# A change to a kernel

A Trainium2 kernel in Tile. Each change is traced through the code before it is run; then its result is given, and at the end why.

## The inputs

From the reference program:

~~~python
D_MODEL = 1024
BATCH = 1
SEQ = 256
DEPTH = 2
A_HEADS = 4
A_DK = 64
A_DV = 64
B_HEADS = 8
B_GROUPS = 2
B_HPG = B_HEADS // B_GROUPS
B_DH = 64
C_HEADS = 4
C_DH = 64
MIX_WIDTH = A_HEADS * A_DV + B_HEADS * B_DH + C_HEADS * C_DH
D_FF = 4 * D_MODEL
ROPE_THETA = 500000.0
ROT_DIM = B_DH // 4
EPS = 1e-6
NEG_BIG = -1e30
POS_BIG = 1e30
TINY = 1e-30
HGRN_CHUNK = 64
CMP_BLOCK = 32
CMP_STRIDE = 16
CMP_HIDDEN = 128
SEL_BLOCK = 64
SEL_TOPK = 16
WINDOW = 512
NSA_QBLOCK = 64
FOX_QBLOCK = 128
IN_SPLIT = (
    A_HEADS * A_DK, A_HEADS * A_DK, A_HEADS * A_DV, A_HEADS * A_DV,
    B_HEADS * B_DH,
    B_GROUPS * B_DH, B_GROUPS * B_DH,
    B_GROUPS * B_DH, B_GROUPS * B_DH,
    B_GROUPS * B_DH, B_GROUPS * B_DH,
    3 * B_HEADS,
    C_HEADS * C_DH, C_HEADS * C_DH, C_HEADS * C_DH, C_HEADS,
)
IN_WIDTH = sum(IN_SPLIT)
kernel_name = "hybrid_hgrn2_nsa_fox_block"
_drawn_inputs = setup_inputs
def setup_inputs(seed: int = 0) -> dict:
    key = jax.random.key(seed)
    ks = jax.random.split(key, 17)
    def nrm(k, shape, scale):
        return jax.random.normal(k, shape, jnp.float32) * scale
    return {
        'x': nrm(ks[0], (BATCH, SEQ, D_MODEL), 1.0),
        'norm1_g': 1.0 + nrm(ks[1], (DEPTH, D_MODEL), 0.02),
        'w_in': nrm(ks[2], (DEPTH, D_MODEL, IN_WIDTH), D_MODEL ** -0.5),
        'hgrn_lb_logits': nrm(ks[3], (DEPTH, A_HEADS * A_DK), 0.1),
        'hgrn_onorm_g': 1.0 + nrm(ks[4], (DEPTH, A_DV), 0.02),
        'nsa_qn_g': 1.0 + nrm(ks[5], (DEPTH, B_DH), 0.02),
        'nsa_kn_g': 1.0 + nrm(ks[6], (DEPTH, B_DH), 0.02),
        'nsa_cmp_pos': nrm(ks[7], (DEPTH, 2, CMP_BLOCK, B_DH), 0.02),
        'nsa_cmp_w1': nrm(ks[8], (DEPTH, 2, CMP_BLOCK * B_DH, CMP_HIDDEN), (CMP_BLOCK * B_DH) ** -0.5),
        'nsa_cmp_w2': nrm(ks[9], (DEPTH, 2, CMP_HIDDEN, B_DH), CMP_HIDDEN ** -0.5),
        'fox_qn_g': 1.0 + nrm(ks[10], (DEPTH, C_DH), 0.02),
        'fox_kn_g': 1.0 + nrm(ks[11], (DEPTH, C_DH), 0.02),
        'fox_fb': 2.0 + nrm(ks[12], (DEPTH, C_HEADS), 0.1),
        'w_o': nrm(ks[13], (DEPTH, MIX_WIDTH, D_MODEL), MIX_WIDTH ** -0.5),
        'norm2_g': 1.0 + nrm(ks[14], (DEPTH, D_MODEL), 0.02),
        'w_up': nrm(ks[15], (DEPTH, D_MODEL, D_FF), D_MODEL ** -0.5),
        'w_down': nrm(ks[16], (DEPTH, D_FF, D_MODEL), D_FF ** -0.5),
    }
def setup_inputs(seed=0):
    import zlib
    import numpy as np
    out = dict(_drawn_inputs(seed))
    spreads = {}
    factors = {'norm1_g': 2.723,
     'hgrn_lb_logits': 4.158,
     'hgrn_onorm_g': 7.522,
     'nsa_qn_g': 8.0,
     'nsa_kn_g': 8.0,
     'nsa_cmp_pos': 8.0,
     'fox_qn_g': 8.0,
     'fox_kn_g': 8.0,
     'fox_fb': 54.576,
     'norm2_g': 5.049}
    for name, (base, spread) in spreads.items():
        noise = np.random.default_rng([zlib.crc32(name.encode()), seed]).standard_normal(out[name].shape)
        drawn = base * np.exp(spread * noise) if base else spread * noise
        out[name] = jnp.asarray(drawn.astype(out[name].dtype))
    for name, factor in factors.items():
        out[name] = (out[name] * factor).astype(out[name].dtype)
    return out
~~~

## The kernel

This version passes the check below. Parts that the changes do not touch are left out, as marked.

~~~python
import math
from contextlib import ExitStack
import numpy as np
import concourse.bass as bass
import concourse.tile as tile
from concourse import mybir
from concourse._compat import with_exitstack
F32 = mybir.dt.float32
F32R = mybir.dt.float32r
U8 = mybir.dt.uint8
AF = mybir.ActivationFunctionType
ALU = mybir.AluOpType
AX = mybir.AxisListType
PSUM = bass.MemoryType.PSUM
P = 128
S = 256
D = 1024
KT = D // P
FF = 4096
DEPTH = 2
DH = 64
EPS = 1e-6
TINY = 1e-30
NEG = -1e30
NCMP = 15
CLAMP = -80.0
THETA = 500000.0
COL = dict(aq=0, af=256, ai=512, ag=768, bq=1024, bkc=1536, bvc=1664, bks=1792, bvs=1920,
           bkw=2048, bvw=2176, bg=2304, cq=2328, ck=2584, cv=2840, cf=3096, end=3100)
CHUNKS = [
# ... lines 31 to 37 left out
    ("q1", [(1280, 1536)]),
    ("vg", [(1920, 2048), (2176, 2304), (2304, 2328), (3096, 3100)]),
    ("cq", [(2328, 2584)]),
    ("ck", [(2584, 2840)]),
    ("cv", [(2840, 3096)]),
]
FIRST = ("cv", "kk", "q0")
ORDER = ("+ag", "+af", "+cmp", "+aq", "kk", "af", "aq", "cmp", "t0", "+vg", "q0", "t1", "t2", "t3", "vg", "b2",
         "b1", "w0", "t4", "w1", "cv", "+ai", "w2", "w3", "ai", "t5", "kc", "b0", "+q1", "q1", "cb0", "t6", "b3",
         "cb1", "pb0", "forget", "a_out", "+ck", "+cq", "ck", "pb1", "cq", "b4", "b5", "b6", "c0", "pb2", "b7",
         "pb3", "c1", "wo0", "pc0", "wo1", "c3", "wo2", "c2", "pc1", "wo3")
WO_LAST = (0, 1, 2, 3)
WBUFS = (5, 6, 5)
SCALE_ACT = (1, 3, 4, 5)
CHUNK_N = {n: sum(b - a for a, b in c) for n, c in CHUNKS}
CHUNK_OFF = {}
_o = 0
for _n, _c in CHUNKS:
    CHUNK_OFF[_n] = _o
    _o += KT * CHUNK_N[_n]
WIN_COLS = _o
C_ID = 0
C_MASK = C_ID + P
C_KCM = C_MASK + 3 * P
C_ROPE = C_KCM + 32
C_ROPEC = C_ROPE + 64
C_BONE = C_ROPEC + 32
C_NEGU = C_BONE + 2
C_HM = C_NEGU + 2 * P
C_CCM = C_HM
C_ONE = C_CCM + 2
C_END = C_ONE + P
V_BQG = 0
V_BKG = 1
V_CQG = 2
V_CKG = 3
V_POS = 4
# ... lines 75 to 77 left out
V_ON = V_BK16 + 16
V_FB = V_ON + 1
V_LB = V_FB + 4
V_G2 = V_LB + 4
V_G1 = V_G2 + KT
V_END = V_G1 + KT
def const_table():
    c = np.zeros((P, C_END + 320), np.float32)
    r = np.arange(P)
    c[:, C_ID:C_ID + P] = np.eye(P)
    c[:, C_MASK + P:C_MASK + 2 * P] = np.where(r[None, :] <= r[:, None], 0.0, NEG)
    n = np.arange(16)
# ... lines 90 to 92 left out
    inv = np.power(np.float32(THETA), -np.arange(0, 16, 2, dtype=np.float32) / np.float32(16)).astype(np.float32)
    def cs(pos):
        a = pos.astype(np.float32)[:, None] * inv[None, :]
        co, si = np.cos(a).astype(np.float32), np.sin(a).astype(np.float32)
        return np.concatenate([co, co, si, si], axis=1)
    for t in range(2):
        c[:, C_ROPE + 32 * t:C_ROPE + 32 * t + 32] = cs(t * P + r)
    for g in range(2):
        c[32 * g:32 * g + NCMP, C_ROPEC:C_ROPEC + 32] = cs(np.arange(NCMP) * 16 + 31)
    c[:64, C_BONE] = 1.0
    c[64:, C_BONE + 1] = 1.0
# ... lines 104 to 110 left out
    c[:, C_CCM] = np.where(r % 32 == 1, -1.0, 0.0)
    c[:, C_ONE:C_ONE + P] = 1.0
    return c
@with_exitstack
def tile_block(ctx: ExitStack, tc: tile.TileContext, x_in, win, wo, wup, wdn, w1, vec, cst, out, dbg=None):
    nc = tc.nc
    V, A, G, PE = nc.vector, nc.scalar, nc.gpsimd, nc.tensor
    dbg = dbg or (lambda name, ap: None)
    A.add_instruction(mybir.InstLoadActFuncSet(
        name=nc.get_next_instruction_name(), act_func_set_id=6, ins=[], outs=[]))
    cpool = ctx.enter_context(tc.tile_pool(name="cpool", bufs=1))
    wpool = ctx.enter_context(tc.tile_pool(name="wpool", bufs=1))
    apool = ctx.enter_context(tc.tile_pool(name="apool", bufs=1))
    pp = ctx.enter_context(tc.tile_pool(name="psum", bufs=1, space=PSUM))
    cnt = [0]
    after = [None]
    last_exp = [None]
    def act_exp(*a, **k):
        if after[0] is None:
            r = A.activation(*a, **k)
        else:
            with tc.issue_after(after[0]):
                r = A.activation(*a, **k)
        last_exp[0] = r.ins
        return r
    def act_sigmoid(*a, **k):
        with tc.issue_after(last_exp[0]):
            return A.activation(*a, **k)
    def T(shape, dt=F32, tag=None, bufs=1, pool=None):
        cnt[0] += 1
        return (pool or apool).tile(shape, dt, name=f"{tag}_{cnt[0]}", tag=tag, bufs=bufs)
    BANKS = {"acc": 2, "pa": 1, "sc": 2, "tr": 2, "pv": 1}
    def bank(tag):
        return T([P, 512], F32, tag, BANKS[tag], pp)
    def s2():
        return T([P, 512], tag="s2", bufs=4)
    def sA():
        return T([P, 512], tag="sA", bufs=3)
    x = T([P, 2, D], tag="x", pool=cpool)
    nc.sync.dma_start(x[:, 0, 0:512], x_in[0:P, 0:512])
    cs = T([P, C_END], tag="cst", pool=cpool)
    nc.sync.dma_start(cs[:, C_ID:C_ID + P], cst[:, C_ID:C_ID + P])
    ident = cs[:, C_ID:C_ID + P]
    hm = T([P, 5, 64], U8, tag="hm", pool=cpool)
    ones_r = T([P, P], F32R, tag="ones_r", pool=cpool)
    Qbd = T([P, 2, 2, S], tag="Qbd", pool=cpool)
    AT = T([P, 8, P], tag="AT", pool=cpool)
    LF = T([P, 2, P], tag="LF", pool=cpool)
    KS = T([P, 2, 512], F32R, tag="KS", pool=cpool)
    KLO = T([P, 1024], F32R, tag="KLO", pool=cpool)
    KC = T([P, 2, 32], F32R, tag="KC", pool=cpool)
    VC = T([96, 2, 192], F32R, tag="VC", pool=cpool)
    PCS = T([P, 8, 96], F32R, tag="PCS", pool=cpool)
    hidT = T([P, 2, 2, 32], tag="hidT", pool=cpool)
    for z in (Qbd, AT, LF, hidT, KC.bitcast(F32), VC.bitcast(F32), PCS.bitcast(F32)):
        G.memset(z, 0.0)
    KLB = KLO[0:64, :].rearrange("p (g n) -> p g n", g=2)
    KLC = KLO[64:128, :].rearrange("p (h t) -> p h t", h=4)
    def load(src, n):
        raw = T([P, 1024], F32, "raw", WBUFS[0], wpool)
        nc.sync.dma_start(raw[:, :n], src)
        return raw
    def load_split(src, n, parts=1):
        raw = load(src, n)
        hi = T([P, 1024], F32R, "whi", WBUFS[1], wpool)
        lo = T([P, 1024], F32R, "wlo", WBUFS[2], wpool)
        for i in range(parts):
            c0 = slice(i * n // parts, (i + 1) * n // parts)
            A.activation(hi[:, c0], raw[:, c0], AF.Copy)
            V.tensor_sub(lo[:, c0], raw[:, c0], hi[:, c0].bitcast(F32))
        return hi, lo
    def mm3(ps, a, w, start, stop):
        (ah, al), (wh, wl) = a, w
        PE.matmul(ps, ah, wh, start=start, stop=False)
        PE.matmul(ps, ah, wl, start=False, stop=False)
        PE.matmul(ps, al, wh, start=False, stop=stop)
    def evac_split(dh, dl, ps):
        A.activation(dh, ps, AF.Copy)
        V.tensor_sub(dl, ps, dh.bitcast(F32))
    def gain_split(dh, dl, ps, gcol):
        A.activation(dh, ps, AF.Copy, scale=gcol)
        V.scalar_tensor_tensor(dl, ps, gcol, dh.bitcast(F32), ALU.mult, ALU.subtract)
    def rsqrt(ss, n, a, b, parts=P, st="n", out=None, rms=None):
        v = T([P, 8], tag=f"rs_v{st}", bufs=2)[:parts, :n]
# ... lines 195 to 197 left out
        if rms is not None:
            for t in range(2):
                V.tensor_scalar(v[:, 4 * t:4 * t + 4], ss[:, 4 * t:4 * t + 4], rms[:, t, a:a + 1], b, ALU.mult, ALU.add)
        elif a is None:
            v = ss
        else:
            V.tensor_scalar(v, ss, a, b, ALU.mult, ALU.add)
        act_exp(y, v, AF.Ln)
        act_exp(y, y, AF.Exp, scale=-0.5)
        V.scalar_tensor_tensor(q, y, -0.5, y, ALU.mult, ALU.mult)
        V.tensor_mul(q, q, v)
        if rms is not None:
            y4 = y.rearrange("p (t h) -> p t h", t=2)
            V.tensor_mul(y4, y4, rms[:, :, 0:1].to_broadcast([P, 2, 4]))
        V.scalar_tensor_tensor(r, q, 1.5, y, ALU.add, ALU.mult)
        return r
    def norm_stats(t):
        junk = T([P, 1024], tag="big0", bufs=4)
        ss = T([P, 4], tag="nss", bufs=4)
        for n in range(2):
            c0 = slice(n * 512, n * 512 + 512)
            A.activation(junk[:, c0], x[:, t, c0], AF.Square, accum_out=ss[:, n:n + 1])
        V.tensor_scalar(ss[:, 2:3], ss[:, 0:1], 1.0 / D, EPS, ALU.mult, ALU.add)
        V.scalar_tensor_tensor(ss[:, 3:4], ss[:, 1:2], 1.0 / D, ss[:, 2:3], ALU.mult, ALU.add)
        return ss[:, 3:4]
    def w_tiles(L, name):
        n = CHUNK_N[name]
        k0 = 0
        for ks in ((4, 4) if n <= 256 else (3, 3, 2)):
            o = CHUNK_OFF[name] + k0 * n
            first = L == 0 and name == FIRST[0] and k0 == 0
            hi, lo = load_split(win[L, :, o:o + ks * n], ks * n, ks if first else 1)
            yield k0, ks, n, hi, lo
            k0 += ks
    def kt_split():
        return [[T([P, 4, S], F32R, "kt4", 6) for _ in range(2)] for _ in range(2)]
    def kt_parts(a, k, sl):
        return a[k // 4][0][:, k % 4, sl], a[k // 4][1][:, k % 4, sl]
    ALL = slice(0, S)
    def gain_splits(a, ks, sl, ps, vt, v0):
        w = (sl.stop - sl.start)
        src = [ps[:, i * w:(i + 1) * w] for i in range(len(ks))]
        for k, p in zip(ks, src):
            A.activation(kt_parts(a, k, sl)[0], p, AF.Copy, scale=vt[:, v0 + k:v0 + k + 1])
        for k, p in zip(ks, src):
            hi, lo = kt_parts(a, k, sl)
            V.scalar_tensor_tensor(lo, p, vt[:, v0 + k:v0 + k + 1], hi.bitcast(F32), ALU.mult, ALU.subtract)
    def begin(L):
        vt = T([P, V_END], tag="vec", bufs=1, pool=cpool)
        if L:
            nc.sync.dma_start(vt, vec[L])
        else:
            nc.sync.dma_start(vt[:, V_G2:], vec[0, :, V_G2:])
        hT = kt_split()
        rms = T([P, 2, 4], tag="rms", bufs=1)
        wg = w_tiles(L, FIRST[0])
        return vt, rms, hT, wg, [next(wg)]
    def norm1(st, t):
        vt, rms, hT, _, _ = st
        for n in range(2):
            ps = bank("tr")
            for b in range(4):
                k = n * 4 + b
                PE.transpose(ps[:, b * P:(b + 1) * P], x[:, t, k * P:(k + 1) * P], ident)
            gain_splits(hT, range(n * 4, n * 4 + 4), slice(t * P, (t + 1) * P), ps, vt, V_G1)
    def norm1_scale(st, t):
        r = rsqrt(norm_stats(t), 1, None, None, out=st[1][:, t, 0:1])
        V.tensor_mul(st[1][:, t, 1:2], r, r)
        V.tensor_scalar(st[1][:, t, 2:3], st[1][:, t, 1:2], 1.0 / DH, None, ALU.mult)
        V.tensor_scalar(st[1][:, t, 3:4], r, -1.0, None, ALU.mult)
# ... lines 268 to 273 left out
    for L in range(DEPTH):
        vt, rms, hT, wg, tile0 = st
        def mm_tok(ps, t, tl, start, stop):
            k0, ks, n, hi, lo = tl
            sl = slice(t * P, (t + 1) * P)
            for k in range(ks):
                kk = k0 + k
                mm3(ps, kt_parts(hT, kk, sl), (hi[:, k * n:(k + 1) * n], lo[:, k * n:(k + 1) * n]),
                    start and kk == 0, stop and kk == KT - 1)
        def proj_tok(name):
            ps = bank("acc")
            for tl in w_tiles(L, name):
                for t in range(2):
                    mm_tok(ps[:, t * 256:(t + 1) * 256], t, tl, t == 0, t == 1)
            return ps
        def proj_feat(name):
            ps = bank("acc")
            for k0, ks, n, hi, lo in w_tiles(L, name):
                for k in range(ks):
                    kk = k0 + k
                    for m in range(2):
                        c0 = k * n + m * P
                        mm3(ps[:, m * S:(m + 1) * S], (hi[:, c0:c0 + P], lo[:, c0:c0 + P]),
                            kt_parts(hT, kk, ALL), kk == 0 and m == 0, kk == KT - 1 and m == 1)
            return ps
        mT = kt_split()
        vA = T([P, 2, 256], tag="m2", bufs=5)
        GA = T([P, 512], tag="m2", bufs=5)
# ... lines 302 to 304 left out
        def a_values(ps):
            for t in range(2):
                A.activation(vA[:, t], ps[:, t * 256:(t + 1) * 256], AF.Copy, scale=rms[:, t, 0:1])
        rowr_ = []
        def rowr():
            if not rowr_:
                ps = bank("tr")
                for t in range(2):
                    dg = s2()[:, 0:P]
                    V.tensor_scalar(dg, ident, rms[:, t, 0:1], None, ALU.mult)
                    PE.matmul(ps[:, t * P:(t + 1) * P], cs[:, C_ONE:C_ONE + P], dg, start=t == 0, stop=t == 1)
                rowr_.append(T([P, S], tag="CC"))
                A.activation(rowr_[0], ps[:, 0:S], AF.Copy)
            return rowr_[0]
        def a_gate(ps):
            y = sA()
            for t in range(2):
                c0 = slice(t * 256, (t + 1) * 256)
                act_sigmoid(y[:, c0], ps[:, c0], AF.Sigmoid, scale=rms[:, t, 0:1])
                V.scalar_tensor_tensor(GA[:, c0], ps[:, c0], rms[:, t, 0:1], y[:, c0], ALU.mult, ALU.mult)
# ... lines 325 to 360 left out
        def a_sigmoids(ps_f):
            a_gate(ready["ag"])
            a_forget(ps_f)
        def a_query(ps_q):
            q0 = sA()
            q0v = q0.rearrange("p (a b) -> p a b", a=2)
            V.scalar_tensor_tensor(q0v, ps_q.rearrange("p (a b) -> p a b", a=2), DH ** -0.5,
                                   rowr()[:, None, :].to_broadcast([P, 2, S]), ALU.mult, ALU.mult)
            V.tensor_mul(qk.rearrange("p a b -> p (a b)"), q0, Kc.rearrange("p a b -> p (a b)"))
            for a in range(2):
                r = slice(64 * a, 64 * a + 64)
                V.tensor_mul(Qbd[r, :, a, :], q0v[r], fT[r])
        th = [fT]
        def a_level(lv):
            Th = th[0]
            h = 1 << lv
# ... lines 377 to 403 left out
        def a_out():
# ... lines 405 to 408 left out
            AO = sA().rearrange("p (a b) -> p a b", a=4)
# ... lines 410 to 426 left out
            oAv = oA.rearrange("p (h d) -> p h d", d=DH)
            V.tensor_mul(oAv, vA.rearrange("p t (h d) -> p (t h) d", d=DH), sd[:, :, None].to_broadcast([P, 8, DH]))
            V.tensor_add(oA, oA, po)
            sq = sA()
            A.activation(sq, oA, AF.Square)
            ss = T([P, 8], tag="ssA", bufs=1)
            V.tensor_reduce(ss, sq.rearrange("p (h d) -> p h d", d=DH), AX.X, ALU.add)
            rs = rsqrt(ss, 8, 1.0 / DH, EPS, st="A")
            V.tensor_mul(oAv, oAv, rs[:, :, None].to_broadcast([P, 8, DH]))
            V.tensor_mul(oA, oA, GA)
            ps = bank("pa")
# ... lines 438 to 443 left out
        def head_norm(ps, nt, nh, a, b, tab=None, parts=P):
            n = nt * nh
            sq = s2()[:parts, :n * DH]
            A.activation(sq, ps, AF.Square)
            ss = T([P, 8], tag="ss", bufs=4)[:parts, :n]
            V.tensor_reduce(ss, sq.rearrange("p (h d) -> p h d", d=DH), AX.X, ALU.add)
            rs = rsqrt(ss, n, a, b, parts, "B", rms=rms if nt == 2 else None)
            xn = s2()[:parts, :n * DH]
            xv = xn.rearrange("p (h d) -> p h d", d=DH)
            V.tensor_mul(xv, ps.rearrange("p (h d) -> p h d", d=DH), rs[:, :, None].to_broadcast([parts, n, DH]))
            if tab is not None:
                x4 = xn.rearrange("p (t h d) -> p t h d", t=nt, d=DH)
                ra = T([P, 2, 4, 16], tag="ra", bufs=1)[:parts, :nt, :nh]
                rb = T([P, 2, 4, 16], tag="rb", bufs=1)[:parts, :nt, :nh]
                V.tensor_mul(ra, x4[:, :, :, 0:16], tab[:, :, 0, :][:, :, None, :].to_broadcast([parts, nt, nh, 16]))
                V.tensor_mul(rb, x4[:, :, :, 0:16], tab[:, :, 1, :][:, :, None, :].to_broadcast([parts, nt, nh, 16]))
                V.tensor_sub(x4[:, :, :, 0:8], ra[:, :, :, 0:8], rb[:, :, :, 8:16])
                V.tensor_add(x4[:, :, :, 8:16], ra[:, :, :, 8:16], rb[:, :, :, 0:8])
            return xn
        def head_transposes(xn, swap=()):
            ptr = bank("tr")
            for i in range(2):
                for j, t in enumerate((1, 0) if i in swap else (0, 1)):
                    PE.transpose(ptr[:, (i * 2 + j) * P:(i * 2 + j + 1) * P],
                                 xn[:, t * 256 + i * P:t * 256 + (i + 1) * P], ident)
            return ptr
        Z = T([P, 2, 2, 144], tag="Z")
        def b_cmp(ps_c):
            pv_ = vt[:, V_POS:V_POS + 32].rearrange("p (w j) -> p w j", w=2)
            for g in range(2):
                G.tensor_copy(Z[:, :, g, P:144], pv_)
                for p in range(2):
                    r = slice(64 * g, 64 * g + 64)
                    src = ps_c[r, :].rearrange("p (w m two) -> p w m two", w=2, two=2)[:, :, :, p]
                    rw = rowr()[r, :].rearrange("p (m two) -> p m two", two=2)[:, :, p]
                    V.tensor_mul(Z[64 * p:64 * p + 64, :, g, 0:P], src, rw[:, None, :].to_broadcast([64, 2, P]))
        def b_keys(ps):
            ptr = head_transposes(head_norm(ps, 2, 4, 2, EPS, tabs["k"]), swap=(0,))
            for g in range(2):
                src = ptr[64 * g:64 * g + 64, :]
                gcol = vt[64 * g:64 * g + 64, V_BKG:V_BKG + 1]
                for i in range(2):
                    A.activation(KS[64 * i:64 * i + 64, g, :], src, AF.Copy, scale=gcol)
                V.scalar_tensor_tensor(KLB[:, g, :], src, gcol, KS[0:64, g, :].bitcast(F32), ALU.mult, ALU.subtract)
        qS = [T([P, 4, S], F32R, "qS", 2) for i in range(2)]
        def b_query(c, ps):
            ptr = head_transposes(head_norm(ps, 2, 4, 1, DH * EPS, tabs["q"]))
            for a in range(2):
                src = ptr[64 * a:64 * a + 64, :].rearrange("p (i t) -> p i t", i=2)
                gcol = vt[64 * a:64 * a + 64, V_BQG:V_BQG + 1]
                dh = qS[a][0:64, 2 * c:2 * c + 2, :]
                A.activation(dh, src, AF.Copy, scale=gcol)
                V.scalar_tensor_tensor(qS[a][64:128, 2 * c:2 * c + 2, :], src, gcol, dh.bitcast(F32),
                                       ALU.mult, ALU.subtract)
        pre_ = []
        def b_compress(w, i):
            if not pre_:
                pre_.append(bank("sc"))
            zf = Z[:, w].rearrange("p g m -> p (g m)")
            raw = load(w1[L, w, :, i * 1024:(i + 1) * 1024], 1024)
            for j8 in range(8):
                j = i * 8 + j8
                PE.matmul(pre_[0][:35, w * P:(w + 1) * P], zf[:, j:j + 273:8], raw[:, j8 * P:(j8 + 1) * P],
                          start=(j == 0), stop=(j == 15))
        def b_compressed():
            pre = pre_[0]
            presb = s2()[:35, 0:256]
            A.activation(presb, pre[:35, 0:256], AF.Copy)
            ph = bank("tr")
            for w in range(2):
                PE.transpose(ph[:, w * 36:w * 36 + 35], presb[:, w * P:(w + 1) * P], cs[0:35, C_ID:C_ID + 35])
            hx = T([P, 2, 2, NCMP], tag="hx")
            for w in range(2):
                pw = ph[:, w * 36:w * 36 + 36]
                bcol = T([P, 1], tag="bcol", bufs=2)
                V.tensor_copy(bcol, pw[:, 16:17])
                V.tensor_scalar(hx[:, w], pw.rearrange("p (g n) -> p g n", g=2)[:, :, 0:NCMP], bcol, None, ALU.add)
            hxf = hx.rearrange("p w g n -> p (w g n)")
            u = T([P, 60], tag="gu")
            V.tensor_mul(u, hxf, hxf)
            V.tensor_scalar(u, u, 0.044715, 1.0, ALU.mult, ALU.add)
            V.tensor_mul(u, u, hxf)
            V.tensor_scalar(u, u, 2.0 * math.sqrt(2.0 / math.pi), CLAMP, ALU.mult, ALU.max)
            act_exp(u, u, AF.Exp, scale=-1.0)
            V.tensor_scalar(u, u, 1.0, None, ALU.add)
            V.reciprocal(u, u)
            V.tensor_mul(hidT[:, :, :, 0:NCMP], hx, u.rearrange("p (w g n) -> p w g n", w=2, g=2))
            pk = bank("sc")
            PE.matmul(pk[0:64, 0:64], hidT[:, 0].rearrange("p g n -> p (g n)"), vt[:, V_W2:V_W2 + 64], start=True, stop=True)
            for g in range(2):
                PE.matmul(pk[0:16, 64 + 64 * g:128 + 64 * g], hidT[:, 1, g, 0:16], vt[:, V_W2 + 64:V_W2 + 128],
                          start=True, stop=True)
            pvv = pk[0:16, 64:192].rearrange("p (g d) -> p g d", g=2)
            A.activation(VC[0:16, :, 64:128], pvv, AF.Copy)
            A.activation(VC[32:48, :, 64:128], pvv, AF.Copy)
            V.tensor_sub(VC[64:80, :, 64:128], pvv, VC[0:16, :, 64:128].bitcast(F32))
            kcn = head_norm(pk[0:64, 0:64], 1, 1, 1.0 / DH, EPS, tbc, 64)
            pkt = bank("tr")
            PE.transpose(pkt[0:64, 0:64], kcn, cs[0:64, C_ID:C_ID + 64])
            src = pkt[0:64, 0:64].rearrange("p (g n) -> p g n", g=2)[:, :, 0:NCMP]
            gcol = vt[0:64, V_BKG:V_BKG + 1]
            for i in range(2):
                r = slice(64 * i, 64 * i + 64)
                A.activation(KC[r, :, 0:NCMP], src, AF.Copy, scale=gcol)
                V.scalar_tensor_tensor(KC[r, :, 16:16 + NCMP], src, gcol, KC[0:64, :, 0:NCMP].bitcast(F32),
                                       ALU.mult, ALU.subtract)
        VS = T([P, 2, 4, DH], tag="VS")
        gate = T([P, 2, 24], tag="gate")
        gv = gate.rearrange("p t (b g h) -> p t b g h", b=3, g=2)
        cfl = T([P, 2, 4], tag="cfl")
        def proj_vals(name):
            ps_v = [bank("acc"), bank("acc")]
            for tl in w_tiles(L, name):
                for t in range(2):
                    mm_tok(ps_v[t][:, :tl[2]], t, tl, True, True)
            return ps_v
        def b_values(ps_v):
            for t in range(2):
                A.activation(VS[:, t].rearrange("p a d -> p (a d)"), ps_v[t][:, 0:256], AF.Copy,
                             scale=rms[:, t, 0:1])
                act_exp(gate[:, t, :], ps_v[t][:, 256:280], AF.Exp, scale=rms[:, t, 3:4])
                V.scalar_tensor_tensor(cfl[:, t, :], ps_v[t][:, 280:284], rms[:, t, 0:1], vt[:, V_FB:V_FB + 4],
                                       ALU.mult, ALU.add)
            gf = gate.rearrange("p t c -> p (t c)")
            V.tensor_scalar(gf, gf, 5.0e34, 1.0, ALU.min, ALU.add)
            V.reciprocal(gf, gf)
        cqS = [T([P, 2, S], F32R, "m2", 5) for i in range(2)]
        CK = T([P, 4, S], F32R, "CK")
        CV = T([P, 2, 4, DH], tag="CV")
        CCh = T([P, S], F32R, "P1", 3)
        CC = T([P, S], F32R, "CC", 1)
        def c_query(ps):
            ptr = head_transposes(head_norm(ps, 2, 4, 1, DH * EPS))
            for a in range(2):
                src = ptr[64 * a:64 * a + 64, :].rearrange("p (i t) -> p i t", i=2)
                gcol = vt[64 * a:64 * a + 64, V_CQG:V_CQG + 1]
                dh = cqS[a][64:128]
                A.activation(dh, src, AF.Copy, scale=gcol)
                V.scalar_tensor_tensor(cqS[a][0:64], src, gcol, dh.bitcast(F32), ALU.mult, ALU.subtract)
        def c_keys(ps):
            ptr = head_transposes(head_norm(ps, 2, 4, 2, EPS))
            ckv = CK.rearrange("p (i a) t -> p a i t", a=2)
            klv = KLC.rearrange("p (i a) t -> p a i t", a=2)
            for a in range(2):
                src = ptr[64 * a:64 * a + 64, :].rearrange("p (i t) -> p i t", i=2)
                gcol = vt[64 * a:64 * a + 64, V_CKG:V_CKG + 1]
                for i in range(2):
                    A.activation(ckv[64 * i:64 * i + 64, a], src, AF.Copy, scale=gcol)
                V.scalar_tensor_tensor(klv[:, a], src, gcol, ckv[64:128, a].bitcast(F32), ALU.mult, ALU.subtract)
        def c_values(ps):
            for t in range(2):
                A.activation(CV[:, t].rearrange("p h d -> p (h d)"), ps[:, t * 256:(t + 1) * 256], AF.Copy,
                             scale=rms[:, t, 0:1])
        def c_forget():
            af_ = cfl.rearrange("p t h -> p (t h)")
            na, w_, d_, z_, l_ = (T([P, 8], tag=f"lf{i}") for i in range(5))
            V.scalar_tensor_tensor(na, af_, -1.0, af_, ALU.mult, ALU.min)
            act_exp(na, na, AF.Exp)
            V.tensor_scalar(w_, na, 1.0, None, ALU.add)
# ... lines 603 to 609 left out
            V.tensor_mul(l_, l_, d_)
            V.scalar_tensor_tensor(l_, af_, 0.0, l_, ALU.min, ALU.subtract)
            lfv = LF.rearrange("p t (h e) -> p t h e", e=32)[:, :, :, 0:2]
            V.tensor_copy(lfv, l_.rearrange("p (t h) -> p t h", t=2)[:, :, :, None].to_broadcast([P, 2, 4, 2]))
            pcs = bank("sc")
            PE.matmul(pcs[:, 0:S], LF[:, 0, :], cs[:, C_NEGU:C_NEGU + S], start=True, stop=False)
            PE.matmul(pcs[:, P:S], LF[:, 1, :], cs[:, C_NEGU:C_NEGU + P], start=False, stop=True)
            A.activation(CCh, pcs[:, 0:S], AF.Copy)
            V.scalar_tensor_tensor(CC, CCh.bitcast(F32), cs[:, C_CCM:C_CCM + 1], pcs[:, 0:S], ALU.mult, ALU.add)
        tri = cs[:, C_MASK + P:C_MASK + 2 * P]
        m_zt = cs[:, C_MASK:C_MASK + 2 * P]
        m_tz = cs[:, C_MASK + P:C_MASK + 3 * P]
        def softmax_part(ps, mask, n, ptile, o, nmx, sm):
            dst = ptile[:, o:o + n]
            V.tensor_tensor_reduce(out=dst, in0=ps, in1=mask, scale=-1.0, scalar=3.0e38,
                                   op0=ALU.add, op1=ALU.min, accum_out=nmx)
            act_exp(dst, dst, AF.Exp, bias=nmx, scale=-1.0, accum_out=sm)
        def scale(p, r, on_act):
            if on_act:
                A.activation(p, p, AF.Copy, scale=r)
            else:
                V.tensor_scalar(p, p, r, None, ALU.mult)
        PCT = [None, None]
        def b_cmp_branch(g):
            ps = bank("sc")
            for j in range(4):
                hd = g * 4 + j
                q_ = qS[hd % 2]
                for t in range(2):
                    sl = slice(t * P, (t + 1) * P)
                    o = (t * 4 + j) * 32
                    PE.matmul(ps[:, o:o + 32], q_[:, hd // 2, sl], KC[:, g, :], start=True, stop=True)
            pc = T([P, 8, 16], tag="pc", bufs=2)
            pcv = pc.rearrange("p (t j) n -> p t j n", t=2)
            psv = ps[:, 0:S].rearrange("p (t j c n) -> p t j c n", t=2, j=4, c=2)
            V.tensor_add(pcv, psv[:, :, :, 0, :],
                         cs[:, C_KCM:C_KCM + 32].rearrange("p (t n) -> p t n", t=2)[:, :, None, :].to_broadcast([P, 2, 4, 16]))
            V.tensor_add(pcv, pcv, psv[:, :, :, 1, :])
            mc = T([P, 8], tag="mc", bufs=2)
            V.tensor_reduce(mc, pc, AX.X, ALU.max)
            V.tensor_scalar(mc, mc, 0.1 * NEG, None, ALU.max)
            V.tensor_sub(pc, pc, mc[:, :, None].to_broadcast([P, 8, 16]))
            act_exp(pc, pc, AF.Exp)
            sc_ = T([P, 8], tag="sc_", bufs=2)
# ... lines 654 to 656 left out
            V.tensor_mul(sc_.rearrange("p (t j) -> p t j", t=2), sc_.rearrange("p (t j) -> p t j", t=2), gv[:, :, 0, g, :])
            V.tensor_mul(pc, pc, sc_[:, :, None].to_broadcast([P, 8, 16]))
            A.activation(PCS[:, :, 0:16], pc, AF.Copy)
            A.activation(PCS[:, :, 64:80], pc, AF.Copy)
            V.tensor_sub(PCS[:, :, 32:48], pc, PCS[:, :, 0:16].bitcast(F32))
            pct = T([96, 4, S], F32R, "PCT", 2)
            for i in range(2):
                ptc = bank("tr")
                for e_ in range(2):
                    for t in range(2):
                        PE.transpose(ptc[0:96, (e_ * 2 + t) * P:(e_ * 2 + t + 1) * P],
                                     PCS[:, t * 4 + i * 2 + e_, :].bitcast(F32), ident)
                A.activation(pct[:, 2 * i:2 * i + 2, :].rearrange("p a b -> p (a b)"), ptc[0:96, :], AF.Copy)
            PCT[g] = pct
        def pv_evac(po, kt):
            evac_split(*kt_parts(mT, kt, ALL), po[:, 0:S])
        PT = {}
        def head_b(g, j):
            hd = g * 4 + j
            pair, par = hd // 2, hd % 2
            pt_ = T([P, 768], tag="big0", bufs=4)
            nmx = T([P, 4], tag="nmx", bufs=4)
            sm = T([P, 4], tag="sm", bufs=4)
            for t, c0, n in ((0, P, 256), (1, 0, 512)):
                ps = bank("sc")
                sl = slice(t * P, (t + 1) * P)
                PE.matmul(ps[:, :n], qS[par][:, pair, sl], KS[:, g, c0:c0 + n], start=True, stop=False)
                PE.matmul(ps[:, :n], qS[par][0:64, pair, sl], KLB[:, g, c0:c0 + n], start=False, stop=True)
                w = n // 2
                for b, m in enumerate((tri, tri) if t == 0 else (m_tz, m_zt)):
                    i = 2 * t + b
                    softmax_part(ps[:, b * w:b * w + w], m, w, pt_, 256 * t + b * w, nmx[:, i:i + 1], sm[:, i:i + 1])
            r = T([P, 4], tag="rr", bufs=4)
            V.reciprocal(r, sm)
            rv = r.rearrange("p (t b) -> p t b", t=2)
            V.tensor_mul(rv, rv, gv[:, :, 1:3, g, j])
            for i, (o, n) in enumerate(((0, P), (P, P), (256, 256), (512, 256))):
                scale(pt_[:, o:o + n], r[:, i:i + 1], i in SCALE_ACT)
            ps0 = bank("tr")
            for i, o in enumerate((0, 384, P, 512)):
                PE.transpose(ps0[:, i * P:(i + 1) * P], pt_[:, o:o + P], ident)
            p0 = T([P, 2, S], tag="P0", bufs=3)
            A.activation(p0.rearrange("p b t -> p (b t)"), ps0, AF.Copy)
            ps1 = bank("tr")
            for i, o in enumerate((256, 640)):
                PE.transpose(ps1[:, i * P:(i + 1) * P], pt_[:, o:o + P], ident)
            p1 = T([P, 2, P], tag="P1", bufs=3)
            A.activation(p1.rearrange("p b t -> p (b t)"), ps1[:, 0:S], AF.Copy)
            PT[hd] = (p0, p1)
        def pv_b(g, jj):
            po = bank("pv")
            def cmp_out(e_):
                PE.matmul(po[:, 0:S], VC[:, g, 64 - 64 * e_:192 - 64 * e_], PCT[g][:, jj * 2 + e_, :],
                          start=(e_ == 0), stop=(e_ == 1))
            cmp_out(0)
            for e_ in range(2):
                o = po[64 * e_:64 * e_ + 64, :]
                p0, p1 = PT[g * 4 + jj * 2 + e_]
                for bi in range(2):
                    PE.matmul(o[:, 0:S], VS[:, 0, bi * 2 + g, :], p0[:, bi, :], start=False, stop=False)
                for bi in range(2):
                    PE.matmul(o[:, P:S], VS[:, 1, bi * 2 + g, :], p1[:, bi, :], start=False, stop=False)
            cmp_out(1)
            pv_evac(po, 2 + g * 2 + jj)
        PTC = {}
        def head_c(hd):
            u_, e_ = hd // 2, hd % 2
            pt_ = T([P, 768], tag="big0", bufs=4)
            nmx = T([P, 4], tag="nmx", bufs=4)
            sm = T([P, 4], tag="sm", bufs=4)
            for t in range(2):
                n = P * (t + 1)
                sl = slice(t * P, (t + 1) * P)
                ps = bank("sc")
                PE.matmul(ps[:, :n], cqS[e_][:, u_, sl], CK[:, hd, 0:n], start=True, stop=False)
                PE.matmul(ps[:, :n], cqS[e_][64:128, u_, sl], KLC[:, hd, 0:n], start=False, stop=False)
                PE.matmul(ps[:, :n], ones_r[32 * hd:32 * hd + 2, :], CC[32 * hd:32 * hd + 2, 0:n], start=False, stop=True)
                softmax_part(ps[:, :n], tri if t == 0 else m_zt, n, pt_, t * P, nmx[:, t:t + 1], sm[:, t:t + 1])
            r = T([P, 4], tag="rr", bufs=4)
            V.reciprocal(r[:, 0:2], sm[:, 0:2])
            for t, (o, n) in enumerate(((0, P), (P, 256))):
                scale(pt_[:, o:o + n], r[:, t:t + 1], t + 4 in SCALE_ACT)
            ps0 = bank("tr")
            for i in range(3):
                PE.transpose(ps0[:, i * P:(i + 1) * P], pt_[:, i * P:(i + 1) * P], ident)
            p0 = T([P, 2, S], tag="P0", bufs=3)
            p0f = p0.rearrange("p b t -> p (b t)")
            A.activation(p0f[:, 0:384], ps0[:, 0:384], AF.Copy)
            PTC[hd] = p0f
        def pv_c(u_):
            po = bank("pv")
            for e_ in range(2):
                hd = u_ * 2 + e_
                o = po[64 * e_:64 * e_ + 64, :]
                PE.matmul(o[:, 0:S], CV[:, 0, hd, :], PTC[hd][:, 0:S], start=True, stop=False)
                PE.matmul(o[:, P:S], CV[:, 1, hd, :], PTC[hd][:, S:S + P], start=False, stop=True)
            pv_evac(po, 6 + u_)
        def wo_tile(n, i, ps, first, last):
            o = (n * 4 + i) * 1024
            hi, lo = load_split(wo[L, :, o:o + 1024], 1024)
            for k in range(2):
                for t in range(2):
                    sl = slice(t * P, (t + 1) * P)
                    mm3(ps[t], kt_parts(mT, 2 * i + k, sl),
                        (hi[:, k * 512:(k + 1) * 512], lo[:, k * 512:(k + 1) * 512]),
                        first and k == 0, last and k == 1)
        tls = [tile0 + list(wg)]
        norm1(st, 1)
        norm1_scale(st, 1)
        for n_ in FIRST[1:]:
            tls.append(list(w_tiles(L, n_)))
        if L == 0:
            nc.sync.dma_start(vt[:, 0:V_G2], vec[0, :, 0:V_G2])
            nc.sync.dma_start(cs[:, P:C_END], cst[:, P:C_END])
            hm_raw = s2()
            nc.sync.dma_start(hm_raw[:, 0:320], cst[:, C_END:C_END + 320])
            V.tensor_copy(hm.rearrange("p a b -> p (a b)"), hm_raw[:, 0:320])
            V.tensor_copy(ones_r, cs[:, C_ONE:C_ONE + P])
        pss = [bank("acc"), bank("acc"), bank("pv")]
        tls = [(ps, tl) for ps, lst in zip(pss, tls) for tl in lst]
        lead = 2 if L == 0 else len(tls)
        for i in range(len(tls) + lead):
            for t, j in ((0, i), (1, i - lead)):
                if 0 <= j < len(tls):
                    ps, tl = tls[j]
                    mm_tok(ps[:, t * 256:(t + 1) * 256], t, tl, t == 0, t == 1)
        rowr()
        tabs = {}
        for nm, c16 in (("q", V_BQ16), ("k", V_BK16)):
            tb = T([P, 2, 2, 16], tag="tab" + nm, bufs=1)
            G.tensor_tensor(tb, cs[:, C_ROPE:C_ROPE + 64].rearrange("p (t c d) -> p t c d", t=2, c=2),
                            vt[:, c16:c16 + 16][:, None, None, :].to_broadcast([P, 2, 2, 16]), ALU.mult)
            tabs[nm] = tb
        tbc = T([64, 1, 2, 16], tag="tabc")
        G.tensor_tensor(tbc[:, 0], cs[0:64, C_ROPEC:C_ROPEC + 32].rearrange("p (c d) -> p c d", c=2),
                        vt[0:64, V_BK16:V_BK16 + 16][:, None, :].to_broadcast([64, 2, 16]), ALU.mult)
        pn = []
        def wo_step(i):
            if not pn:
                pn.extend((bank("acc"), bank("acc")))
            n_wo[0] += 1
            wo_tile(0, i, pn, n_wo[0] == 1, n_wo[0] == 4)
        n_wo = [0]
        ready = dict(zip(FIRST, pss))
        chunk = {
            "ag": (proj_tok, None), "ai": (proj_tok, a_values), "af": (proj_feat, a_sigmoids), "aq": (proj_feat, a_query),
            "cmp": (proj_feat, b_cmp), "kk": (proj_tok, b_keys), "q0": (proj_tok, lambda ps: b_query(0, ps)),
            "q1": (proj_tok, lambda ps: b_query(1, ps)), "cq": (proj_tok, c_query), "ck": (proj_tok, c_keys),
            "cv": (proj_tok, c_values), "vg": (proj_vals, b_values),
        }
        step = {
            "t": a_level, "w": lambda i: b_compress(i // 2, i % 2), "kc": b_compressed, "a_out": a_out,
            "cb": b_cmp_branch, "b": lambda i: head_b(i // 4, i % 4), "pb": lambda i: pv_b(i // 2, i % 2),
            "c": head_c, "pc": pv_c, "forget": c_forget, "wo": wo_step,
        }
        for name in ORDER:
            if name[0] == "+":
                ready[name[1:]] = chunk[name[1:]][0](name[1:])
            elif name in chunk:
                chunk[name][1](ready[name])
            elif name[-1].isdigit():
                step[name[:-1]](int(name[-1]))
            else:
                step[name]()
        hT = kt_split()
        for n in range(2):
            c0 = slice(n * 512, n * 512 + 512)
            if n == 1:
                pn = [bank("pa"), bank("pv")]
                for k, i in enumerate(WO_LAST):
                    wo_tile(1, i, pn, k == 0, k == 3)
            for t in range(2):
                V.tensor_add(x[:, t, c0], x[:, t, c0], pn[t])
            for p in range(2):
                ps = bank("tr")
# ... lines 832 to 843 left out
        def up(b):
# ... lines 845 to 847 left out
            for i in range(4):
                o = b * 4096 + i * 1024
                hi, lo = load_split(wup[L, :, o:o + 1024], 1024)
                for k in range(2):
                    kk = i * 2 + k
                    for m in range(4):
                        c0 = slice(k * 512 + m * P, k * 512 + m * P + P)
                        mm3(pu[m // 2][:, (m % 2) * S:(m % 2) * S + S], (hi[:, c0], lo[:, c0]),
                            kt_parts(hT, kk, ALL), kk == 0 and m % 2 == 0, kk == KT - 1 and m % 2 == 1)
            for i in range(2):
                rl = s2()
                A.activation(rl, pu[i], AF.Relu)
                V.tensor_mul(rl, rl, rl)
# ... lines 861 to 863 left out
        def mm_down(t, n, w, u, i, first, last):
            hi, lo = w
            sl = slice(t * P, (t + 1) * P)
            c0 = slice(n * 512, n * 512 + 512)
            mm3(po4[t][n], (u[0][:, i, sl], u[1][:, i, sl]), (hi[:, c0], lo[:, c0]), first, last)
        def finish(t):
            for n in range(2):
                c0 = slice(n * 512, n * 512 + 512)
                V.scalar_tensor_tensor(x[:, t, c0], po4[t][n], rs2[t], x[:, t, c0], ALU.mult, ALU.add)
                if L == DEPTH - 1:
                    nc.sync.dma_start(out[t * P:(t + 1) * P, c0], x[:, t, c0])
# ... lines 875 to 905 left out
def pack(i):
# ... lines 907 to 919 left out
    w1 = np.ascontiguousarray(np.asarray(i["nsa_cmp_w1"]).reshape(DEPTH, 2, 16, P, P).transpose(0, 1, 3, 2, 4)
                              .reshape(DEPTH, 2, P, 2048))
    vec = np.zeros((DEPTH, P, V_END), f)
    def col(dst, g, rot):
        c = np.ones((DEPTH, 2, DH), f)
        lo = 16 if rot else 0
        c[:, :, lo:] = np.asarray(g)[:, None, lo:]
        vec[:, :, dst] = c.reshape(DEPTH, P)
# ... lines 928 to 936 left out
    vec[:, :, V_ON] = np.tile(np.asarray(i["hgrn_onorm_g"]), (1, 2))
# ... lines 938 to 944 left out
def kernel(**inputs):
# ... lines 946 to 949 left out
    ap = {k: nc.dram_tensor(f"in_{k}_dram", v.shape, mybir.dt.from_np(v.dtype), kind="ExternalInput").ap()
          for k, v in arrs.items()}
    out = nc.dram_tensor("out_0_dram", (S, D), F32, kind="ExternalOutput").ap()
# ... lines 953 to 958 left out
~~~

## The check

Each version is built for the chip and then run in the instruction-level simulator with its race detector on. The run must end, and the outputs must be finite and agree with the reference within bounds. A version can fail by a data race, a semaphore race, a deadlock, NaN or inf, wrong values, a read of memory that it has not written, or a refusal by the build. The simulator fills memory that was never written with NaN and refuses most reads of bytes that still belong to an earlier tile. Tile gives a tile its slot at its first write; tiles of one tag take their slots in the order in which the code first writes them, while other ready work may be reordered; a deadlock over slots is found when the kernel is built. The race detector takes semaphore waits and drains, with what follows from them, as order. Queue order serves between TensorE's matmuls and transposes, except in the row-tile case below; on another engine it does not order a compute instruction's write after an earlier compute instruction's read, whatever the distance. It also counts as data races, when nothing orders them, two engines on one PSUM bank and 32-partition quadrant, reads included; two matmuls from different row tiles of one tiling mode into one bank and quadrant; and two Pool instructions in which different Q7 cores both read or both write the same 16 partitions, the cores being counted from each operand's start partition. A wait on an engine's compute instruction covers its earlier compute instructions. Most reads of SBUF or PSUM bytes last written under another tensor's name are refused, padding included.

## Change 1, to the kernel above

~~~diff
--- before.py
+++ after.py
@@ -47,7 +47,7 @@
          "cb1", "pb0", "forget", "a_out", "+ck", "+cq", "ck", "pb1", "cq", "b4", "b5", "b6", "c0", "pb2", "b7",
          "pb3", "c1", "wo0", "pc0", "wo1", "c3", "wo2", "c2", "pc1", "wo3")
 WO_LAST = (0, 1, 2, 3)
-WBUFS = (5, 6, 5)
+WBUFS = (4, 6, 5)
 SCALE_ACT = (1, 3, 4, 5)
 CHUNK_N = {n: sum(b - a for a, b in c) for n, c in CHUNKS}
 CHUNK_OFF = {}
@@ -152,20 +152,22 @@
     nc.sync.dma_start(cs[:, C_ID:C_ID + P], cst[:, C_ID:C_ID + P])
     ident = cs[:, C_ID:C_ID + P]
     hm = T([P, 5, 64], U8, tag="hm", pool=cpool)
-    ones_r = T([P, P], F32R, tag="ones_r", pool=cpool)
+    sel_r = T([P, 4], F32R, tag="sel_r", pool=cpool)
     Qbd = T([P, 2, 2, S], tag="Qbd", pool=cpool)
     AT = T([P, 8, P], tag="AT", pool=cpool)
     LF = T([P, 2, P], tag="LF", pool=cpool)
     KS = T([P, 2, 512], F32R, tag="KS", pool=cpool)
-    KLO = T([P, 1024], F32R, tag="KLO", pool=cpool)
+    KLB = T([P, 2, 512], F32R, tag="KLB", pool=cpool)
+    KLC = T([P, 4, S], F32R, tag="KLC", pool=cpool)
     KC = T([P, 2, 32], F32R, tag="KC", pool=cpool)
     VC = T([96, 2, 192], F32R, tag="VC", pool=cpool)
     PCS = T([P, 8, 96], F32R, tag="PCS", pool=cpool)
     hidT = T([P, 2, 2, 32], tag="hidT", pool=cpool)
-    for z in (Qbd, AT, LF, hidT, KC.bitcast(F32), VC.bitcast(F32), PCS.bitcast(F32)):
+    for z in (Qbd, AT, LF, hidT, KC.bitcast(F32), VC.bitcast(F32), PCS.bitcast(F32), KLB[64:128].bitcast(F32),
+              KLC[0:64].bitcast(F32), sel_r.bitcast(F32)):
         G.memset(z, 0.0)
-    KLB = KLO[0:64, :].rearrange("p (g n) -> p g n", g=2)
-    KLC = KLO[64:128, :].rearrange("p (h t) -> p h t", h=4)
+    for h_ in range(4):
+        G.memset(sel_r[32 * h_:32 * h_ + 2, h_:h_ + 1].bitcast(F32), 1.0)
     def load(src, n):
         raw = T([P, 1024], F32, "raw", WBUFS[0], wpool)
         nc.sync.dma_start(raw[:, :n], src)
@@ -484,7 +486,7 @@
                 gcol = vt[64 * g:64 * g + 64, V_BKG:V_BKG + 1]
                 for i in range(2):
                     A.activation(KS[64 * i:64 * i + 64, g, :], src, AF.Copy, scale=gcol)
-                V.scalar_tensor_tensor(KLB[:, g, :], src, gcol, KS[0:64, g, :].bitcast(F32), ALU.mult, ALU.subtract)
+                V.scalar_tensor_tensor(KLB[0:64, g, :], src, gcol, KS[0:64, g, :].bitcast(F32), ALU.mult, ALU.subtract)
         qS = [T([P, 4, S], F32R, "qS", 2) for i in range(2)]
         def b_query(c, ps):
             ptr = head_transposes(head_norm(ps, 2, 4, 1, DH * EPS, tabs["q"]))
@@ -496,22 +498,25 @@
                 V.scalar_tensor_tensor(qS[a][64:128, 2 * c:2 * c + 2, :], src, gcol, dh.bitcast(F32),
                                        ALU.mult, ALU.subtract)
         pre_ = []
-        def b_compress(w, i):
+        raw1 = []
+        def b_compress(i):
             if not pre_:
                 pre_.append(bank("sc"))
-            zf = Z[:, w].rearrange("p g m -> p (g m)")
-            raw = load(w1[L, w, :, i * 1024:(i + 1) * 1024], 1024)
-            for j8 in range(8):
-                j = i * 8 + j8
-                PE.matmul(pre_[0][:35, w * P:(w + 1) * P], zf[:, j:j + 273:8], raw[:, j8 * P:(j8 + 1) * P],
-                          start=(j == 0), stop=(j == 15))
+            if i % 2 == 0:
+                raw1[:] = [load(w1[L, w, :, i * 512:i * 512 + 1024], 1024) for w in range(2)]
+            for j4 in range(4):
+                j, c0 = i * 4 + j4, (i % 2 * 4 + j4) * P
+                for w in range(2):
+                    PE.matmul(pre_[0][64 * w:64 * w + 35, 0:P], Z[:, w].rearrange("p g m -> p (g m)")[:, j:j + 273:8],
+                              raw1[w][:, c0:c0 + P], start=(j == 0), stop=(j == 15))
         def b_compressed():
             pre = pre_[0]
-            presb = s2()[:35, 0:256]
-            A.activation(presb, pre[:35, 0:256], AF.Copy)
+            presb = s2()[:, 0:P]
             ph = bank("tr")
             for w in range(2):
-                PE.transpose(ph[:, w * 36:w * 36 + 35], presb[:, w * P:(w + 1) * P], cs[0:35, C_ID:C_ID + 35])
+                r = slice(64 * w, 64 * w + 35)
+                A.activation(presb[r], pre[r, 0:P], AF.Copy)
+                PE.transpose(ph[:, w * 36:w * 36 + 35], presb[r], cs[r, C_ID + 64 * w:C_ID + 64 * w + 35])
             hx = T([P, 2, 2, NCMP], tag="hx")
             for w in range(2):
                 pw = ph[:, w * 36:w * 36 + 36]
@@ -583,7 +588,7 @@
         def c_keys(ps):
             ptr = head_transposes(head_norm(ps, 2, 4, 2, EPS))
             ckv = CK.rearrange("p (i a) t -> p a i t", a=2)
-            klv = KLC.rearrange("p (i a) t -> p a i t", a=2)
+            klv = KLC[64:128].rearrange("p (i a) t -> p a i t", a=2)
             for a in range(2):
                 src = ptr[64 * a:64 * a + 64, :].rearrange("p (i t) -> p i t", i=2)
                 gcol = vt[64 * a:64 * a + 64, V_CKG:V_CKG + 1]
@@ -681,7 +686,7 @@
                 ps = bank("sc")
                 sl = slice(t * P, (t + 1) * P)
                 PE.matmul(ps[:, :n], qS[par][:, pair, sl], KS[:, g, c0:c0 + n], start=True, stop=False)
-                PE.matmul(ps[:, :n], qS[par][0:64, pair, sl], KLB[:, g, c0:c0 + n], start=False, stop=True)
+                PE.matmul(ps[:, :n], qS[par][:, pair, sl], KLB[:, g, c0:c0 + n], start=False, stop=True)
                 w = n // 2
                 for b, m in enumerate((tri, tri) if t == 0 else (m_tz, m_zt)):
                     i = 2 * t + b
@@ -709,13 +714,11 @@
                 PE.matmul(po[:, 0:S], VC[:, g, 64 - 64 * e_:192 - 64 * e_], PCT[g][:, jj * 2 + e_, :],
                           start=(e_ == 0), stop=(e_ == 1))
             cmp_out(0)
-            for e_ in range(2):
-                o = po[64 * e_:64 * e_ + 64, :]
-                p0, p1 = PT[g * 4 + jj * 2 + e_]
-                for bi in range(2):
-                    PE.matmul(o[:, 0:S], VS[:, 0, bi * 2 + g, :], p0[:, bi, :], start=False, stop=False)
-                for bi in range(2):
-                    PE.matmul(o[:, P:S], VS[:, 1, bi * 2 + g, :], p1[:, bi, :], start=False, stop=False)
+            for bi in range(2):
+                for t in range(2):
+                    for e_ in range(2):
+                        PE.matmul(po[64 * e_:64 * e_ + 64, t * P:S], VS[:, t, bi * 2 + g, :],
+                                  PT[g * 4 + jj * 2 + e_][t][:, bi, :], start=False, stop=False)
             cmp_out(1)
             pv_evac(po, 2 + g * 2 + jj)
         PTC = {}
@@ -729,8 +732,8 @@
                 sl = slice(t * P, (t + 1) * P)
                 ps = bank("sc")
                 PE.matmul(ps[:, :n], cqS[e_][:, u_, sl], CK[:, hd, 0:n], start=True, stop=False)
-                PE.matmul(ps[:, :n], cqS[e_][64:128, u_, sl], KLC[:, hd, 0:n], start=False, stop=False)
-                PE.matmul(ps[:, :n], ones_r[32 * hd:32 * hd + 2, :], CC[32 * hd:32 * hd + 2, 0:n], start=False, stop=True)
+                PE.matmul(ps[:, :n], cqS[e_][:, u_, sl], KLC[:, hd, 0:n], start=False, stop=False)
+                PE.matmul(ps[:, :n], sel_r[:, hd:hd + 1].to_broadcast([P, P]), CC[:, 0:n], start=False, stop=True)
                 softmax_part(ps[:, :n], tri if t == 0 else m_zt, n, pt_, t * P, nmx[:, t:t + 1], sm[:, t:t + 1])
             r = T([P, 4], tag="rr", bufs=4)
             V.reciprocal(r[:, 0:2], sm[:, 0:2])
@@ -745,11 +748,11 @@
             PTC[hd] = p0f
         def pv_c(u_):
             po = bank("pv")
-            for e_ in range(2):
-                hd = u_ * 2 + e_
-                o = po[64 * e_:64 * e_ + 64, :]
-                PE.matmul(o[:, 0:S], CV[:, 0, hd, :], PTC[hd][:, 0:S], start=True, stop=False)
-                PE.matmul(o[:, P:S], CV[:, 1, hd, :], PTC[hd][:, S:S + P], start=False, stop=True)
+            for t in range(2):
+                for e_ in range(2):
+                    hd = u_ * 2 + e_
+                    PE.matmul(po[64 * e_:64 * e_ + 64, t * P:S], CV[:, t, hd, :], PTC[hd][:, t * S:t * P + S],
+                              start=t == 0, stop=t == 1)
             pv_evac(po, 6 + u_)
         def wo_tile(n, i, ps, first, last):
             o = (n * 4 + i) * 1024
@@ -771,7 +774,6 @@
             hm_raw = s2()
             nc.sync.dma_start(hm_raw[:, 0:320], cst[:, C_END:C_END + 320])
             V.tensor_copy(hm.rearrange("p a b -> p (a b)"), hm_raw[:, 0:320])
-            V.tensor_copy(ones_r, cs[:, C_ONE:C_ONE + P])
         pss = [bank("acc"), bank("acc"), bank("pv")]
         tls = [(ps, tl) for ps, lst in zip(pss, tls) for tl in lst]
         lead = 2 if L == 0 else len(tls)
@@ -805,7 +807,7 @@
             "cv": (proj_tok, c_values), "vg": (proj_vals, b_values),
         }
         step = {
-            "t": a_level, "w": lambda i: b_compress(i // 2, i % 2), "kc": b_compressed, "a_out": a_out,
+            "t": a_level, "w": b_compress, "kc": b_compressed, "a_out": a_out,
             "cb": b_cmp_branch, "b": lambda i: head_b(i // 4, i % 4), "pb": lambda i: pv_b(i // 2, i % 2),
             "c": head_c, "pc": pv_c, "forget": c_forget, "wo": wo_step,
         }
~~~

### Trace

1. Hunks in order.
- `WBUFS` (5,6,5)→(4,6,5): tag "raw" drops to 4 slots.
- `ones_r` becomes `sel_r` [128,4]; `KLO` splits into `KLB` [128,2,512] and `KLC` [128,4,256]; new Pool memsets on `KLB[64:128]`, `KLC[0:64]`, `sel_r`.
- `b_keys` writes `KLB[0:64, g, :]`.
- `b_compress(i)`: two "raw" tiles live at once; both w groups in bank `pre_[0]` ("sc"), partitions `64*w:64*w+35`, columns 0:128.
- `b_compressed`: `presb` rows 0:35 and 64:99; two transposes into `ph` ("tr").
- `c_keys` writes `KLC[64:128]`.
- `head_b`: second matmul contracts 128 rows.
- `pv_b`: loop order, bank "pv".
- `head_c`: full `KLC`, broadcast `sel_r` column against full `CC`.
- `pv_c`: loop order and start/stop flags.
- The copy into `ones_r` goes; step "w" calls `b_compress` directly.

2. Space per partition. `KLO` 4096 B becomes 4096 + 4096 B (+4096). "raw" loses a slot (−4096 B). `ones_r` 512 B becomes 16 B. Net growth is zero or below.

3. Do 4 "raw" slots deadlock? "w0" loads two tiles, read by matmuls until "w1"; between them lies only "t4". "w2" loads two more, read until "w3". ORDER has "w1","cv","+ai","w2": "+ai" loads 2 tiles through `load_split`, each released after `A.activation(hi…)` and `V.tensor_sub(lo…)`. Sequence of first writes: a0, a1 (w0), ai0, ai1, b0, b1 (w2). b0 needs one slot free: a0 is released by the w1 matmuls, which need only `Z`, `pre_[0]` and a0/a1, all earlier in code order. At most two tiles are held across steps, against 4 slots. No cycle forms.

4. New memsets. `G.memset(sel_r, 0.0)` then `G.memset(sel_r[32*h_:32*h_+2, h_:h_+1], 1.0)` for starts 0, 32, 64, 96. The Trainium skill, "GPSIMD Engine Reference", warns that consecutive Pool instructions are no barrier between Q7 cores. Counted from the start partition, core 0 writes partitions 32:34, which core 2 zeroed. Both writes are on the same tile and overlap in bytes, so Tile records a write-after-write dependency and puts a wait there. The four 1.0 memsets fall in 16-partition groups 0, 2, 4, 6: disjoint among themselves. `KLB[64:128]` and `KLC[0:64]` are different tiles, each with one Pool write.

5. `KLB` in `head_b`. Rows 0:64 come from `V.scalar_tensor_tensor(KLB[0:64, g, :], …)` in "kk", before "b2"; rows 64:128 are zeroed once. `qS[a][64:128]` holds the finite low part of q, written in `b_query`; heads 0–3 use pair 0,1 ("q0"), heads 4–7 pair 2,3 ("q1", before "b4"). low × 0 adds 0, so the sum equals the old `[0:64]` product.

6. `KLC` in `head_c`. `cqS[a][0:64]` is the low part, `[64:128]` the high part. `KLC[0:64]` is zero, `KLC[64:128]` is written by `c_keys`. Product: high q × low k, as before. `sel_r[:, hd]` is 1 on rows 32hd, 32hd+1, so the matmul sums `CC` rows 32hd and 32hd+1, the same as `ones_r` did. All 128 rows of `CC` are now read: `V.scalar_tensor_tensor(CC, CCh…, pcs[:, 0:S]…)` writes the full tile, from `pcs[:, 0:S]` with M=128 and zeroed `LF` columns, so they are finite. Is a step-0 stationary operand legal? Dim 0 still steps one partition; on a zero free step for weights the Trainium skill does not say. This remains a possible build refusal.

7. `b_compress` indices. i=0: load `0:1024`, j=0..3, c0=0..384. i=1: j=4..7, c0=512..896. i=2: load `1024:2048`, j=8..11, c0=0..384. i=3: j=12..15, c0=512..896, stop at j=15. `w1` is 2048 wide, in bounds. `[j:j+273:8]` gives 35 elements, last index 15+272=287 < 288. Flags: w=0 writes quadrants 0–1, w=1 quadrants 2–3 (64:99). The start at j=0, w=1 clears bits only in quadrants 2–3, so w=0's partial sum survives. Both use K=128 from partition 0: same row tile, different column tiles, disjoint quadrants.

8. `pv_b`. `cmp_out(0)` starts over 128 partitions, columns 0:256. t=0: `p0[:, bi, :]` is 256 wide into 0:256; t=1: `p1[:, bi, :]` is 128 wide into 128:256. All eight matmuls accumulate with start False, the same set as before in another order; shapes agree.

9. `pv_c`. t=0: `PTC[hd][:, 0:256]` into columns 0:256, start True, e_=0 on quadrants 0–1, e_=1 on quadrants 2–3. t=1: `[256:384]` into 128:256, accumulating. The second start touches only partitions 64:128, and `p0f[:, 0:384]` is what `head_c` wrote.

10. `b_compressed` copies. `A.activation(presb[r], pre[r, 0:P])` reads rows 0:35 and 64:99, both written in step 7. The identity slice `cs[64:99, 64:99]` is a 35×35 identity on the same partitions as `presb[64:99]`. Values are right. Both copies are on ScalarE, after the last matmul into `pre`.

11. `b_compressed` transposes. The two instructions:
- w=0: `PE.transpose(ph[:, 0:35], presb[0:35], cs[0:35, 0:35])`
- w=1: `PE.transpose(ph[:, 36:71], presb[64:99], cs[64:99, 64:99])`

The Trainium skill, "TensorE: Matmul & The Clock Gate", states that a transpose is a matmul and that the row tile follows the start partition of the operands. K=35 in both, so the tiling mode is the same; the row tiles are 0 and 64. Both outputs are 128 partitions of one `ph = bank("tr")`, all four quadrants. The Trainium skill, "PSUM — Partial Sum Buffer", states that different row tiles must not access one bank together and that software must synchronise them. Formerly both took `cs[0:35, …]` and started at partition 0, one row tile, where queue order served.

12. Does any wait order transpose 1 after transpose 0? Transpose 1 waits on the ScalarE copy of `presb[64:99]`. That copy depends on the matmuls into `pre` and the "s2" slot, and is written after transpose 0 in code, but transpose 0 reads `presb[0:35]`, disjoint rows, so no write-after-read edge is required. The outputs are disjoint columns of one tile on one engine, which Tile leaves to queue order, and the check does not accept queue order across row tiles. No printed line waits on transpose 0 before transpose 1. The pair is unordered in one bank and quadrant, in step "kc" of layer 0. A dependency on the whole `presb` tile, making copy 1 wait on transpose 0, would close it.

13. Weighing. Space, slots, padded operands, indices and PSUM flags close in steps 2–10. The broadcast weight of step 6 is a possible refusal at build time, unsupported by any stated rule. The unordered transposes of steps 11–12 follow from the printed lines and come at "kc", before any `head_c`. Lines left out of `const_table`, `c_forget` and `a_out` do not decide this. Forecast: the race detector reports the two row-tile writes into `ph` as a data race.

Verdict before the run: it fails with a data race (chance of passing: 22 in 100).

### Result

The version failed with a data race.

~~~text
PsumBankConflict: PSUM bank conflict (core 0): PE WRITE(tr_193_1080) and the earlier PE WRITE(tr_193_1080) both use PSUM bank 1, partitions 0-31, and nothing orders them: the earlier instruction is PE instruction #535 and engine PE is only synchronized with PE instructions through #530. PSUM collision: two Tensor Engine matmuls from different row tiles (stationary operands at SBUF partitions 0 and 64, tiling mode 64x128) write the same PSUM bank quadrant (partitions 0-127 and 0-127) without ordering. The PE array runs different row tiles of one tiling mode concurrently; on trn2 this is NRT error 1004 (PSUM_COLLISION) at 4 or more fp32 columns per matmul and silently wrong sums at 1-2 columns.
Prior Instruction I-1082 :  PE Matmult wait:S[Activation_49]>=91 out=[dt.float32@tr_193_1080_set:[[512, 128], [1, 35]]] in=[dt.float32@cst_2_70_set:[[1028, 35], [1, 35]], dt.float32@s2_192_1079_set:[[512, 35], [1, 128]]] start_tensor_calc=True stop_tensor_calc=True is_transpose=True tile_size=(64, 128) tile_position=(0, 0)  update:S[PE_49]++1
Current Instruction I-1084 :  PE Matmult wait:S[Activation_49]>=92 out=[dt.float32@tr_193_1080_set+36:[[512, 128], [1, 35]]] in=[dt.float32@cst_2_70_set+65856:[[1028, 35], [1, 35]], dt.float32@s2_192_1079_set+32768:[[512, 35], [1, 128]]] start_tensor_calc=True stop_tensor_calc=True is_transpose=True tile_size=(64, 128) tile_position=(64, 0)  update:S[PE_49]++1
~~~

## Trying a fix

Steps 11 and 12 found this fault. I-1082 and I-1084 are the two transposes into `ph` (tr_193), at tile positions (0, 0) and (64, 0) in mode 64x128, both in PSUM bank 1; PE is known done only through #530, not #535. One full-height transpose removes the second row tile.

~~~diff
--- before.py
+++ after.py
@@ -513,12 +513,13 @@
             pre = pre_[0]
             presb = s2()[:, 0:P]
+            G.memset(presb, 0.0)
             ph = bank("tr")
             for w in range(2):
                 r = slice(64 * w, 64 * w + 35)
                 A.activation(presb[r], pre[r, 0:P], AF.Copy)
-                PE.transpose(ph[:, w * 36:w * 36 + 35], presb[r], cs[r, C_ID + 64 * w:C_ID + 64 * w + 35])
+            PE.transpose(ph[:, 0:P], presb, ident)
             hx = T([P, 2, 2, NCMP], tag="hx")
             for w in range(2):
-                pw = ph[:, w * 36:w * 36 + 36]
+                pw = ph[:, w * 64:w * 64 + 36]
                 bcol = T([P, 1], tag="bcol", bufs=2)
                 V.tensor_copy(bcol, pw[:, 16:17])
~~~

One transpose contracts all 128 rows, so no second row tile exists. The memset makes rows 35:64 and 99:128 of `presb` finite, and Tile orders the copies after it. The result columns are 0:35 and 64:99, where `pw` now looks. No bank or slot is added. Remaining risks are Pool's first write to an "s2" slot and a fault in the later `head_b`, `head_c`, `pv_b` or `pv_c`; these weigh little. Chance of passing: 86 in 100.

The patched version passed the check.

The run confirms that no unordered pair of row tiles is left: one transpose of all 128 rows writes `ph`. It also accepts the Pool memset of the "s2" tile and the later `head_b`, `head_c`, `pv_b` and `pv_c`. The patched version was not run on a chip. The patch cures the fault and keeps the two-group layout of `pre`; it gives up the chance that the w=0 transpose overlaps the w=1 copy, and adds a memset.

## Why change 1 failed

The deciding rule is in the message and in the Trainium skill, "PSUM — Partial Sum Buffer": different row tiles must not access one bank at the same time, and software must synchronize them. In the original kernel both transposes read `presb` and `cs[0:35, …]` from partition 0, one row tile, where queue order serves.

A chip would be harmed whenever the two overlap: that page reports error 1004 at 4 or more fp32 columns, and each write has 35 (chip not run).

The trace in hindsight. Steps 11 and 12 decided it, and both hold.

The result settles two doubts. No dependency on the whole `presb` tile orders the pair (step 12). The broadcast `sel_r` weight of step 6 was not refused: the build went through, and the patched version keeps that line; the simulator pass settles nothing about it on a chip. Step 6 took the finiteness of `CC` partly from left-out lines of `c_forget` and `const_table`, and step 4 assumed Tile's wait between the `sel_r` memsets. Step 4 also cleared the `KLB[64:128]` memset on the ground that it is a separate tile, which is not enough: the check's Pool rule goes by 16 partitions, and core 0 there writes partitions 64:80, which core 4 writes in the full-height memsets. The pass of the patched version, which keeps those lines, clears it.

To carry over. When a change moves the SBUF operands of a matmul or PE transpose with a short contraction to another start partition, or brings the outputs of such instructions into one bank, work out the row tile of each TensorE write into the same PSUM bank and quadrant. Such writes from different row tiles of one tiling mode need a wait or an explicit drain between them, separate banks or quadrants, or operands brought to one row tile, even when their columns are disjoint.
